# A change to a kernel

A Trainium2 kernel in Tile. Each change is traced through the code before it is run; then its result is given, and at the end why.

## The inputs

From the reference program:

~~~python
D_MODEL = 2048
BATCH = 1
SEQ = 256
DEPTH = 2
GRID_W = 64
CTX_LEN = 256
MIX_WIDTH = D_MODEL
A_HEAD_DIM = 128
A_WIDTH = D_MODEL // 2
A_HEADS = A_WIDTH // A_HEAD_DIM
B_HEADS = 4
B_VAL_WIDTH = D_MODEL // 2
B_VAL_DIM = B_VAL_WIDTH // B_HEADS
B_KEY_WIDTH = B_VAL_WIDTH // 2
B_KEY_DIM = B_KEY_WIDTH // B_HEADS
GATE_RANK = 16
GLA_GATE_TEMP = 16.0
C_HEAD_DIM = 128
C_HEADS = D_MODEL // (2 * C_HEAD_DIM)
C_VAL_DIM = 2 * C_HEAD_DIM
Q_BLOCK = 128
CHUNK = 32
ROPE_BASE = 10000.0
EPS = 1e-6
N_EVEN = (DEPTH + 1) // 2
N_ODD = DEPTH // 2
EVEN_IN_WIDTH = 4 * A_WIDTH + 2 * B_KEY_WIDTH + B_VAL_WIDTH + 2 * GATE_RANK + MIX_WIDTH
ODD_IN_WIDTH = 4 * MIX_WIDTH
kernel_name = "hybrid_hgrn2_gla_diffattn_dit"
_drawn_inputs = setup_inputs
def setup_inputs(seed: int = 0) -> dict:
    key = jax.random.key(seed)
    ks = jax.random.split(key, 20)
    f32 = jnp.float32
    D = D_MODEL
    def nrm(k, shape, scale):
        return jax.random.normal(k, shape, f32) * scale
    return {
        "x": nrm(ks[0], (BATCH, SEQ, D), 1.0),
        "c": nrm(ks[1], (BATCH, D), 1.0),
        "ctx": nrm(ks[2], (BATCH, CTX_LEN, D), 1.0),
        "c_ctx": nrm(ks[3], (D,), 1.0),
        "norm_gain": 1.0 + nrm(ks[4], (DEPTH, D), 0.02),
        "w_ada": nrm(ks[5], (DEPTH, D, 3 * D), 0.5 * D ** -0.5),
        "b_ada": nrm(ks[6], (DEPTH, 3 * D), 0.02),
        "lb_logits": nrm(ks[7], (DEPTH + 1, A_WIDTH), 0.1),
        "w_in_even": nrm(ks[8], (N_EVEN, D, EVEN_IN_WIDTH), D ** -0.5),
        "w_a2": nrm(ks[9], (N_EVEN, 2, GATE_RANK, B_KEY_WIDTH), GATE_RANK ** -0.5),
        "b_a2": nrm(ks[10], (N_EVEN, 2, B_KEY_WIDTH), 0.1),
        "a_out_gain": 1.0 + nrm(ks[11], (N_EVEN, A_HEAD_DIM), 0.02),
        "b_out_gain": 1.0 + nrm(ks[12], (N_EVEN, B_VAL_DIM), 0.02),
        "w_out_even": nrm(ks[13], (N_EVEN, MIX_WIDTH, D), MIX_WIDTH ** -0.5),
        "w_in_odd": nrm(ks[14], (N_ODD, D, ODD_IN_WIDTH), D ** -0.5),
        "q_norm_gain": 1.0 + nrm(ks[15], (N_ODD, C_HEAD_DIM), 0.02),
        "k_norm_gain": 1.0 + nrm(ks[16], (N_ODD, C_HEAD_DIM), 0.02),
        "lambda_qk": nrm(ks[17], (N_ODD, 4, C_HEAD_DIM), 0.1),
        "c_out_gain": 1.0 + nrm(ks[18], (N_ODD, C_VAL_DIM), 0.02),
        "w_out_odd": nrm(ks[19], (N_ODD, MIX_WIDTH, D), MIX_WIDTH ** -0.5),
    }
def setup_inputs(seed=0):
    import zlib
    import numpy as np
    out = dict(_drawn_inputs(seed))
    spreads = {}
    factors = {'norm_gain': 7.25,
     'lb_logits': 8.0,
     'b_a2': 8.0,
     'a_out_gain': 8.0,
     'b_out_gain': 8.0,
     'q_norm_gain': 8.0,
     'k_norm_gain': 8.0,
     'c_out_gain': 8.0}
    for name, (base, spread) in spreads.items():
        noise = np.random.default_rng([zlib.crc32(name.encode()), seed]).standard_normal(out[name].shape)
        drawn = base * np.exp(spread * noise) if base else spread * noise
        out[name] = __import__('jax').numpy.asarray(drawn.astype(out[name].dtype))
    for name, factor in factors.items():
        out[name] = (out[name] * factor).astype(out[name].dtype)
    return out
~~~

## The kernel

This version passes the check below. Parts that the changes do not touch are left out, as marked.

~~~python
import math
from contextlib import ExitStack, nullcontext
import concourse.bass as bass
import concourse.tile as tile
from concourse import mybir
from concourse._compat import with_exitstack
F32 = mybir.dt.float32
F32R = mybir.dt.float32r
BF16 = mybir.dt.bfloat16
I32 = mybir.dt.int32
AF = mybir.ActivationFunctionType
ALU = mybir.AluOpType
AX = mybir.AxisListType
PSUM = bass.MemoryType.PSUM
P = 128
D = 2048
KT = D // P
T = 512
NL = 256
SUB = 32
EPS = 1e-6
LAM_INIT = 0.8 - 0.6 * math.exp(-0.3 * 1)
ATT_SCALE = 128 ** -0.5
V_GAIN = 0
V_BADA = V_GAIN + 2 * KT
V_LB = V_BADA + 2 * 48
V_BA2 = V_LB + 24
V_AG = V_BA2 + 8
V_BG = V_AG + 1
V_QG = V_BG + 2
V_KG = V_QG + 1
V_LAM = V_KG + 1
V_CG = V_LAM + 4
NV = V_CG + 2
CHUNKS = ((0,), (1,), (2, 3), (4, 5), (6, 7), (8, 9), (10, 11), (12, 13), (14, 15))
WAVE_BUFS = 1
SQ_TAGS = ("wh", "wl", "ar", "wh", "wl", "ar", "wh", "wl")
SQ_ENDS = (3, 7, 11, 13, 14, 15)
ADA_BUFS = 8
DOT_BUFS = 3
FILL = ((), tuple((p, 2) for p in range(6)), (), ((0, 4),), ((2, 6),), ((3, 8),), ((4, 8),), ((5, 8),), ((0, 8),))
GLA_WAITS = (4, 2, 2, 3)
NORM_WAITS = {"k": 2, "q": 3}
ATT_WAITS = (6, 2, 3, 2, 2, 2)
RAW_BUFS = 3
WH_BUFS = 3
WL_BUFS = 3
LNEXP = "natural_log_exp_and_others"
SCR_ODD = 6
U_GATE = 84
Y_GATE = 11
Y_STOP = 16
RATES = (0.3, 1.0, 0.4, 1.2, 1.5)
def view(t, off, *dims):
    return bass.AP(t.tensor, t.offset + off, [tuple(t.ap[0])] + [tuple(d) for d in dims])
@with_exitstack
def dit_two_layers(ctx: ExitStack, tc, xT, cc, crow, vecs, w_as, w_as3, w_ad, w_ab, w_wv, w_wq, w_e, w_zz, w_a2, w_eo, w_o, w_oo,
                   consts, rope, masks, outT):
    nc = tc.nc
    pe, act, dve, pool = nc.tensor, nc.scalar, nc.vector, nc.gpsimd
    cp = ctx.enter_context(tc.tile_pool(name="const", bufs=1))
    hp = ctx.enter_context(tc.tile_pool(name="h", bufs=1))
    rp = ctx.enter_context(tc.tile_pool(name="res", bufs=1))
    wp = ctx.enter_context(tc.tile_pool(name="w", bufs=3))
    accp = ctx.enter_context(tc.tile_pool(name="acc", bufs=4, space=PSUM))
    auxp = ctx.enter_context(tc.tile_pool(name="aux", bufs=4, space=PSUM))
    def acc(name):
        return accp.tile([P, T], F32, tag="acc", name=name)
    def aux(name):
        return auxp.tile([P, T], F32, tag="aux", name=name)
    sc = cp.tile([P, KT, 2], F32, name="sc")
    nc.sync.dma_start(sc, cc)
    vec = cp.tile([P, NV], F32, name="vec")
    nc.sync.dma_start(vec, vecs)
    cst = cp.tile([P, 258], F32, name="cst")
    nc.sync.dma_start(cst, consts)
    ident = cst[:, 0:128]
    ones = cst[:, 128:256]
    sel = cst[:, 256:258]
    msk = cp.tile([P, 160], I32, name="msk")
    ones_r = cp.tile([P, P], F32R, name="ones_r")
    act.copy(ones_r, ones)
    epsc = cp.tile([P, 1], F32, name="epsc")
    pool.memset(epsc, EPS)
    mod = cp.tile([P, 2, 48, 2], F32, name="mod")
    gs = cp.tile([P, 2, KT, 2], F32, name="gs")
    part = cp.tile([P, 64, 2, 2], F32, name="part")
    rstd = cp.tile([P, T], F32, name="rstd")
    pace, lows = [None], [None]
    def split(src, dst_hi, dst_lo, eng=None):
        act.copy(dst_hi, src)
        r = (eng or dve).tensor_sub(dst_lo, src, dst_hi.bitcast(F32))
        lows[0] = r.ins
        if eng is None:
            pace[0] = r.ins
    def sum_squares(ps, srcs, width, sqs, hi, lo, wait=2):
        for i, (src, sq) in enumerate(zip(srcs, sqs)):
            act.activation(sq, src, AF.Square)
            if i:
                dve.tensor_tensor(sqs[0], sqs[0], sq, ALU.add)
        act.copy(hi.bitcast(F32R), sqs[0])
        dve.scalar_tensor_tensor(lo.bitcast(F32R), sqs[0], EPS * len(srcs), hi, ALU.add, ALU.subtract)
        yield wait
        pe.matmul(ps[:, :width], ones_r, hi.bitcast(F32R), start=True, stop=False)
        pe.matmul(ps[:, :width], ones_r, lo.bitcast(F32R), start=False, stop=True)
    def load(src, name):
        raw = wp.tile([P, 1024], F32, tag="raw", name=name, bufs=RAW_BUFS)
        n = src.shape[-1]
        nc.sync.dma_start(raw[:, :n], src)
        return raw[:, :n]
    def load_split(src, name, eng=None, raw=None):
        raw = load(src, "raw" + name) if raw is None else raw
        n = raw.shape[-1]
        wh = wp.tile([P, 1024], F32R, tag="wh", name="wh" + name, bufs=WH_BUFS)[:, :n]
        wl = wp.tile([P, 1024], F32R, tag="wl", name="wl" + name, bufs=WL_BUFS)[:, :n]
        split(raw, wh, wl, eng)
        return wh, wl
    live = []
    def tick(n=1):
        for _ in range(n):
            for t in list(live):
                t[1] -= 1
                if t[1] == 0:
                    live.remove(t)
                    start(t[0])
    def start(g):
        n = next(g, "end")
        if n != "end":
            live.append([g, n or 2])
    def flush():
        while live:
            tick()
    def gains(layer, k0, n):
        g = gs[:, layer, k0:k0 + n, :]
        dve.tensor_scalar(g, mod[:, layer, KT + k0:KT + k0 + n, :], 1.0, None, ALU.add)
        dve.tensor_tensor(g, g, view(vec, V_GAIN + layer * KT + k0, (1, n), (0, 2)), ALU.mult)
    def bada(layer, f0, n, ncond):
        return view(vec, V_BADA + layer * 48 + f0, (1, n), (0, ncond))
    table = {"set": None, "last": None}
    def fn(name, out, in_, func, **kw):
        if table["last"] is None:
            r = act.activation(out, in_, func, **kw)
        elif name == LNEXP and table["set"] != LNEXP:
            with tc.issue_after(table["last"]):
                pre = act.preload_act_table_set(LNEXP)
            with tc.issue_after(pre.ins):
                r = act.activation(out, in_, func, **kw)
        else:
            with tc.issue_after(table["last"]):
                r = act.activation(out, in_, func, **kw)
        table["last"], table["set"] = r.ins, name
    def refine(r, ss_ps, n, width, t):
        dve.scalar_tensor_tensor(t[:, :width], ss_ps[:, :width], -0.5 / n, r[:, :width], ALU.mult, ALU.mult)
        dve.tensor_tensor(t[:, :width], t[:, :width], r[:, :width], ALU.mult)
        dve.scalar_tensor_tensor(r[:, :width], t[:, :width], 1.5, r[:, :width], ALU.add, ALU.mult)
    def rstd_from(ss_ps, n, width, name, scr, tag="scr", bufs=3, eps=None):
        r = scr.tile([P, T], F32, tag=tag, name=name, bufs=bufs)
        fn(LNEXP, r[:, :width], ss_ps[:, :width], AF.Ln, scale=1.0 / n, bias=0.0 if eps is None else eps)
        fn(LNEXP, r[:, :width], r[:, :width], AF.Exp, scale=-0.5)
        return r
    hb, hh, hl, xt = [None] * KT, [None] * KT, [None] * KT, [None] * KT
    segs = (slice(0, NL), slice(NL, T))
    def new_h(layer, k):
        hb[k] = hp.tile([P, 2, T], F32R, tag=f"h{k}", name=f"h{layer}_{k}")
        hh[k], hl[k] = hb[k][:, 0, :], hb[k][:, 1, :]
    def make_h(layer, k, c, t, rstd):
        seg, shift = segs[c], mod[:, layer, k, c:c + 1]
        dve.scalar_tensor_tensor(t, xt[k][:, seg], gs[:, layer, k, c:c + 1], rstd[:, seg], ALU.mult, ALU.mult)
        made[0] = act.activation(hh[k][:, seg], t, AF.Identity, bias=shift).ins
        dve.scalar_tensor_tensor(hl[k][:, seg], t, shift, hh[k][:, seg].bitcast(F32), ALU.add, ALU.subtract)
    made, partial = [None], {}
    def proj(units, c0, width, name, h_hi=None, h_lo=None, part=None, k1=KT, eng=None, early=None, raw=None):
        a, b = h_hi or hh, h_lo or hl
        sofar, k0 = partial.get(part, (None, 0))
        ps = (acc if k1 == KT else aux)(name)
        for half in range(2):
            ks, ke = max(k0, 8 * half), min(k1, 8 * half + 8)
# ... lines 178 to 183 left out
            for k in range(ks, ke):
# ... lines 185 to 188 left out
                pe.matmul(ps[:, :width], w2, x1, start=False, stop=(k == k1 - 1))
                if k1 == KT and width == T and k == (ks + ke) // 2 - 1:
                    tick()
            if k1 == KT:
                tick()
        if k1 < KT:
            home = rp if part < 2 or k0 else early
            new = sofar if sofar is not None and part < 2 else home.tile(
                [P, T], F32, tag=f"r{8 + part}", name=f"part{part}_{k1}")
            partial[part] = (new, k1)
        if sofar is not None:
            out = new if k1 < KT else sofar
            dve.tensor_tensor(out, ps, sofar, ALU.add)
# ... lines 202 to 205 left out
    def proj_lat(units, name, hb2):
        ps = acc(name)
        both = ps.rearrange("p (a b) -> p a b", a=2)
        for half in range(2):
# ... lines 210 to 216 left out
            if half:
                pe.matmul(both, w1, hb2[k], start=False, stop=True)
            tick()
        return ps[:, :NL], ps[:, NL:T]
    def v_mms(pss, wh, wl, ks, ts=range(4)):
        for t in ts:
            for kk, k in enumerate(ks):
                w1, w2 = wh[:, kk * T:(kk + 1) * T], wl[:, kk * T:(kk + 1) * T]
                x1, x2 = hh[k][:, t * P:(t + 1) * P], hl[k][:, t * P:(t + 1) * P]
                pe.matmul(pss[t], x1, w1, start=(k == 0), stop=False)
                pe.matmul(pss[t], x1, w2, start=False, stop=False)
                r = pe.matmul(pss[t], x2, w1, start=False, stop=(k == KT - 1))
        return r.ins
    def vgroup(units, name):
        pss = [acc(f"{name}_{t}") for t in range(4)]
        for u in range(8):
            wh, wl = load_split(units[u], f"{name}_{u}")
            for ts in ((0, 1), (2, 3)):
                v_mms(pss, wh, wl, (2 * u, 2 * u + 1), ts)
                tick()
        return pss
    with tc.tile_pool(name="startup", bufs=1) as sp:
        c32 = sp.tile([P, KT, 32], F32, name="c32")
        pool.memset(c32, 0.0)
        fn("silu", c32[:, :, 0:2], sc, AF.Silu)
        b1g = sp.tile([P, KT], F32, name="b1g")
        dve.tensor_scalar(b1g, vec[:, V_BADA + KT:V_BADA + 2 * KT], 1.0, None, ALU.add)
        dve.tensor_tensor(b1g, b1g, vec[:, V_GAIN:V_GAIN + KT], ALU.mult)
        sb0 = sp.tile([P, 2, D], F32, name="sb0")
        def spread(c):
            for j in range(4):
                ps = (aux if j == 3 else acc)(f"sb0_{c}_{j}")
                for i in range(4):
                    pe.matmul(ps[:, i * P:(i + 1) * P], view(c32, (4 * j + i) * 32 + c, (0, P)), ident,
                                  start=True, stop=True)
                dve.tensor_copy(sb0[:, c, j * T:(j + 1) * T], ps)
        for c in range(2):
            spread(c)
        ada = {}
        queue, done = [None], dict(FILL[1])
        def fetch(dst, src):
            with tc.issue_after(queue[0]) if queue[0] is not None else nullcontext():
                queue[0] = nc.sync.dma_start(dst, src).ins
        def loads(ch, u0, u1):
            if ch > last:
                return
            n = len(on_pe(ch)) * P
            ad, ap = ada.setdefault(ch, ([], []))
            for part in ("ap", "ad") if ch == 2 else ("ad", "ap"):
                for h in range(2 if part == "ad" and u0 and len(CHUNKS[ch]) > 1 else 0):
                    ad.append(sp.tile([P, 1024], F32, tag="ar", name=f"ad{ch}_{h}", bufs=DOT_BUFS))
                    fetch(ad[h], w_ad[ch - 2, h])
                for u in range(u0, u1 if part == "ap" else u0):
                    ap.append(sp.tile([P, 768], F32, tag="ap", name=f"ap{ch}_{u}", bufs=ADA_BUFS)[:, :2 * n])
                    fetch(ap[u], (w_as if ch < 2 else w_as3)[8 * (ch if ch < 2 else ch - 2) + u])
        def dots(ch):
            if len(CHUNKS[ch]) == 1:
                return None
            pd = sp.tile([P, 2, 2], F32, tag="pd", name=f"pd{ch}", bufs=2)
            for h, raw in enumerate(ada[ch][0]):
                junk = sp.tile([P, 1024], BF16, tag="scr", name=f"aj{ch}_{h}", bufs=3)
                for c, dst in ((0, junk), (1, raw)):
                    dve.scalar_tensor_tensor(dst, raw, 1.0, sb0[:, c, h * 1024:(h + 1) * 1024], ALU.mult, ALU.mult,
                                             accum_out=pd[:, h, c:c + 1])
            return pd
        def on_pe(ch):
            return [(f, k) for f in (1, 0) for k in CHUNKS[ch]][:3]
        def rows(ch, mx, u0, u1):
            n = len(on_pe(ch)) * P
            for u in range(u0, u1):
                raw = ada[ch][1][u]
                for i in range(2):
                    k = u * 2 + i
                    g = 32 * (k % 4)
                    r = pe.matmul(mx[g:g + 32, :n], c32[:, k, :], raw[:, i * n:(i + 1) * n],
                                  start=(k < 4), stop=(k >= 12), tile_position=(0, g))
            return r.ins
        def mods(ch, mx, pd):
            tiles = on_pe(ch)
            n = len(tiles)
            rs = sp.tile([P, T], F32, tag="rs", name=f"rs{ch}")
            with tc.issue_after(squares[13]) if ch == 0 else nullcontext():
                act.copy(rs[:, :n * P], mx[:, :n * P])
            with tc.issue_after(sums[3]) if ch == 0 else nullcontext():
                for i in range(n):
                    pe.transpose(mx[:, i * P:(i + 1) * P], rs[:, i * P:(i + 1) * P], ident)
            m4 = sp.tile([P, 4, 2], F32, tag="m4", name=f"m4_{ch}")
            dve.tensor_reduce(m4[:, :n, :], view(mx, 0, (128, n), (1, 2), (32, 4)), AX.X, ALU.add)
            for i, (f, k) in enumerate(tiles):
                src = m4[:, i, :]
                if f == 0:
                    dve.tensor_scalar(mod[:, 0, k, :], src, vec[:, V_BADA + k:V_BADA + k + 1], None, ALU.add)
                else:
                    dve.tensor_scalar(gs[:, 0, k, :], src, vec[:, V_GAIN + k:V_GAIN + k + 1], b1g[:, k:k + 1],
                                      ALU.mult, ALU.add)
            if pd is not None:
                k = CHUNKS[ch][1]
                dve.scalar_tensor_tensor(mod[:, 0, k, :], pd[:, 0, :], vec[:, V_BADA + k:V_BADA + k + 1], pd[:, 1, :],
                                         ALU.add, ALU.add)
        def normed(ch):
            for k in CHUNKS[ch]:
                dve.tensor_tensor(xt[k], xt[k], rstd, ALU.mult)
        def make_h0(ch):
            for k in CHUNKS[ch]:
                new_h(0, k)
                if ch < 2:
                    for c in range(2):
                        make_h(0, k, c, sp.tile([P, T], F32, tag="scr", name=f"ht0_{k}_{c}", bufs=3)[:, :NL], rstd)
                    continue
                t = sp.tile([P, T], F32, tag="scr", name=f"ht0_{k}", bufs=3)
                for c in range(2):
                    act.activation(t[:, segs[c]], xt[k][:, segs[c]], AF.Identity, bias=mod[:, 0, k, c:c + 1],
                                   scale=gs[:, 0, k, c:c + 1])
                made[0] = act.copy(hh[k], t).ins
                dve.tensor_sub(hl[k], t, hh[k].bitcast(F32))
        def wave_load(ch):
            k0, nk = CHUNKS[ch][0], len(CHUNKS[ch])
            raws = []
            for what, src, n in (("wv", w_wv, T), ("wq", w_wq, 256)):
                raws.append(wp.tile([P, 1024], F32, tag="raw", name=f"raw{what}{ch}", bufs=RAW_BUFS)[:, :nk * n])
                fetch(raws[-1], src[k0 // 2][:, (k0 % 2) * n:(k0 % 2 + nk) * n])
            return raws
        def fill_load(ch, p, k1):
            k0 = done.get(p, 0)
            done[p] = k1
            raw = wp.tile([P, 1024], F32, tag="raw", name=f"rawfill{ch}", bufs=RAW_BUFS)[:, :(k1 - k0) * P]
            fetch(raw, w_e[U_GATE + 2 * p][:, k0 * P:k1 * P])
            return raw
        def wave_split(ch, raws):
            out = []
            for what, n, raw in zip(("wv", "wq"), (T, 256), raws):
                wh, wl = [sp.tile([P, 2 * n], F32R, tag=f"{what}{x}", name=f"{what}{x}{ch}",
                                  bufs=WAVE_BUFS)[:, :raw.shape[-1]] for x in "hl"]
                split(raw, wh, wl, dve)
                out.append((wh, wl))
            return out
        def wave_q(ch, w2h, w2l):
            for i in range(2):
                for kk, k in enumerate(CHUNKS[ch]):
                    o = kk * 256 + i * P
                    w1, w2 = w2h[:, o:o + P], w2l[:, o:o + P]
                    pe.matmul(wq[i], w1, hh[k], start=(k == 0), stop=False)
                    pe.matmul(wq[i], w1, hl[k], start=False, stop=False)
                    pe.matmul(wq[i], w2, hh[k], start=False, stop=(k == KT - 1))
        last = len(CHUNKS) - 1
        ss0 = aux("ss0")
        for k in range(KT):
            t = rp.tile([P, T], F32, tag=f"r{(k + 8) % KT}", name=f"x0_{k}")
            fetch(t, xT[k])
            xt[k] = t
            if k == 7:
                loads(0, 0, 8)
        raws = wave_load(0)
        loads(1, 0, 4)
        loads(1, 4, 8)
        early = [sp.tile([P, 1024], F32, tag="ar", name=f"early{i}", bufs=DOT_BUFS) for i in range(2)]
        early = [early[i // 4][:, i % 4 * 256:(i % 4 + 1) * 256] for i in range(len(FILL[1]))]
        for (p, _), raw in zip(FILL[1], early):
            fetch(raw, w_e[U_GATE + 2 * p][:, :256])
        squares, sums, group = [], [], []
        for k in range(KT):
            if k % 2 == 0:
                sq = (sp if k // 2 in (2, 5) else wp).tile([P, 2, T], F32, tag=SQ_TAGS[k // 2], name=f"sq0_{k}", bufs=3)
            group.append(sq[:, k % 2, :])
            with tc.issue_after(squares[-1]) if k else nullcontext():
                squares.append(act.activation(group[-1], xt[k], AF.Square).ins)
            if len(group) > 1:
                dve.tensor_tensor(group[0], group[0], group[-1], ALU.add)
            if k in SQ_ENDS:
                sums.append(pe.matmul(ss0, ones, group[0], start=(k == 3), stop=(k == KT - 1)).ins)
                group = []
            if k == 7:
                mx = aux("mx0")
                rows(0, mx, 0, 8)
        nc.sync.dma_start(msk, masks)
        fn(LNEXP, rstd, ss0, AF.Ln, scale=1.0 / D, bias=epsc)
        fn(LNEXP, rstd, rstd, AF.Exp, scale=-0.5)
        with tc.issue_after(table["last"]):
            wn = wave_split(0, raws)
        wv = [acc(f"wv{t}") for t in range(4)]
        wq = [aux(f"wq{t}") for t in range(2)]
        pd = None
        for ch in range(last + 1):
            if ch:
                wvw, wqw = wn
                mx = aux(f"mx{ch}")
                with tc.issue_after(lows[0]):
                    pd = dots(ch)
                with tc.issue_after(sums[-1]) if ch == 1 else nullcontext():
                    r = rows(ch, mx, 0, 4)
                fills = early if ch == 1 else [fill_load(ch, p, k1) for p, k1 in FILL[ch]]
                loads(ch + 1, 0, 4)
                raws = wave_load(ch)
                with tc.issue_after(r):
                    r = v_mms(wv, *wvw, CHUNKS[ch - 1])
                with tc.issue_after(r):
                    r = rows(ch, mx, 4, 8)
                loads(ch + 1, 4, 8)
            mods(ch, mx, pd)
            make_h0(ch)
            if ch == 0:
                first_h = made[0]
            else:
                with tc.issue_after(made[0]):
                    wn = wave_split(ch, raws)
            if 0 < ch < last:
                normed(ch + 1)
            if ch:
                with tc.issue_after(r):
                    wave_q(ch - 1, *wqw)
            for i, (p, k1) in enumerate(FILL[ch]):
                with tc.issue_after(first_h) if ch == 1 else nullcontext():
                    proj(w_e[U_GATE + 2 * p:U_GATE + 2 * p + 2], 0, T, f"fill{p}_{k1}", part=p, k1=k1, early=sp,
                         raw=fills[i])
        wvw, wqw = wn
        v_mms(wv, *wvw, CHUNKS[last])
        wave_q(last, *wqw)
    with tc.tile_pool(name="evenlong", bufs=1) as lp:
        def load_cond(half):
            sb = lp.tile([P, 2, 1024], F32, tag="sb", name=f"sb{half}")
            for c in range(2):
                o = c * D + half * 1024
                nc.sync.dma_start(sb[:, c, :], crow[:, o:o + 1024].broadcast_to([P, 1024]))
            for c in range(2):
                fn("silu", sb[:, c, :], sb[:, c, :], AF.Silu)
            return sb
        def ada_dot(pool_, src, name, sb, outs, bufs):
            raw = pool_.tile([P, 1024], F32, tag="ar", name=f"ar{name}", bufs=bufs)
            nc.sync.dma_start(raw, src)
            for i, (c, o) in enumerate(outs):
                if i + 1 < len(outs):
                    dst = lp.tile([P, 1024], BF16, tag="aj", name=f"aj{name}")
                else:
                    dst = raw
                with tc.issue_after(pace[0]) if pool_ is lp else nullcontext():
                    dve.scalar_tensor_tensor(dst, raw, 1.0, sb[:, c, :], ALU.mult, ALU.mult, accum_out=o)
        with tc.tile_pool(name="even", bufs=1) as ep:
            smask = ep.tile([P, 1056], BF16, name="smask")
            pool.memset(smask, 1.0)
            pool.memset(view(smask, 0, (33, 32)), 0.0)
            gmask = ep.tile([P, 40], F32, name="gmask")
            pool.memset(gmask, 1.0)
            pool.memset(view(gmask, 0, (5, 8)), 0.0)
            Dz = ep.tile([P, 4, SUB], F32, name="Dz")
            pool.memset(Dz, 0.0)
            def finish_part(layer, f0, p0, conds):
                c0, nco = conds[0], len(conds)
                o = mod[:, layer, f0:f0 + 16, c0:c0 + nco]
                dve.tensor_tensor(o, part[:, p0:p0 + 16, 0, c0:c0 + nco], part[:, p0:p0 + 16, 1, c0:c0 + nco], ALU.add)
                dve.tensor_tensor(o, o, bada(layer, f0, 16, nco), ALU.add)
            def bg_ada():
                for h in range(2):
                    sb = load_cond(h)
                    for i in range(64):
                        conds = (1,) if i >= 48 else (0, 1)
                        ada_dot(lp, w_ab[h, i], f"b{h}_{i}", sb, [(c, part[:, i, h, c:c + 1]) for c in conds], 5)
                        if h == 1 and i == 15:
                            finish_part(0, 32, 0, (0, 1))
                        if h == 1 and i == 31:
                            finish_part(1, 0, 16, (0, 1))
                        if h == 1 and i == 47:
                            finish_part(1, 16, 32, (0, 1))
                            gains(1, 0, KT)
                        if h == 1 and i == 63:
                            finish_part(1, 32, 48, (1,))
                        yield
            rate = [0.0]
            def bg_rated():
                due = 0.0
                g = bg_ada()
                while True:
                    due += rate[0]
                    while due >= 1.0:
                        due -= 1.0
                        if next(g, "end") == "end":
                            return
                    yield
            start(bg_rated())
            lb = ep.tile([P, 8], F32, name="lb")
            olb = ep.tile([P, 8], F32, name="olb")
            nolb = ep.tile([P, 8], F32, name="nolb")
            lbt = ep.tile([P, 24], F32, name="lbt")
            lg = vec[:, V_LB:V_LB + 24]
            dve.tensor_tensor(lb, lg[:, 0:8], lg[:, 8:16], ALU.max)
            dve.tensor_tensor(lb, lb, lg[:, 16:24], ALU.max)
            dve.tensor_tensor(view(lbt, 0, (8, 3), (1, 8)), view(vec, V_LB, (8, 3), (1, 8)),
                              view(lb, 0, (0, 3), (1, 8)), ALU.subtract)
            fn(LNEXP, lbt, lbt, AF.Exp)
# ... lines 505 to 513 left out
            def new_lap(nm):
                lap = ep.tile([P, 2, 16, 33], F32, tag="lap", name=f"lap{nm}")
                pool.memset(view(lap, 0, (33, 32)), 0.0)
                return lap
            def decays(nm, lap, escale):
                lf = lap.rearrange("p a b c -> p (a b c)")
                dve.tensor_tensor_scan(lf, smask, lf, 0.0, ALU.mult, ALU.add)
                Pt = ep.tile([P, 40], F32, tag="Pt", name=f"Pt{nm}")
# ... lines 522 to 524 left out
                X = ep.tile([P, 200], F32, tag="X", name=f"X{nm}", bufs=2)
# ... lines 526 to 530 left out
            def factors(nm, lap, escale):
                EP = ep.tile([P, 2, T], F32, tag="EP", name=f"EP{nm}")
                EN = ep.tile([P, 2, T], F32, tag="EN", name=f"EN{nm}")
                cum = view(lap, 1, (527, 2), (33, 16), (1, 32))
                fn(LNEXP, EN.rearrange("p a (b c) -> p a b c", c=32), cum, AF.Exp, scale=-escale)
                fn(LNEXP, EP.rearrange("p a (b c) -> p a b c", c=32), cum, AF.Exp, scale=escale)
                return EP, EN
            def keys(qk, EP, EN, X):
                dve.tensor_tensor(EN[:, 0, :], EN[:, 0, :], qk[:, 0, :], ALU.mult)
                dve.tensor_tensor(EP[:, 1, :], EP[:, 1, :], qk[:, 2, :], ALU.mult)
                pool.tensor_tensor(view(qk, 0, (128, 3), (32, 4), (1, 32)), view(EN, 0, (128, 3), (32, 4), (1, 32)),
                                   view(X, 4, (25, 3), (5, 4), (0, 32)), ALU.mult)
                pool.tensor_tensor(view(qk, 2 * T, (128, 4), (32, 4), (1, 32)),
                                   view(EP, T, (128, 4), (32, 4), (1, 32)),
                                   view(X, 100, (25, 4), (1, 4), (0, 32)), ALU.mult)
            def gla(nm, qk, lap, EP, EN, X, vt, vc, dv, gcol, ridx):
                Q = ep.tile([P, 4, 5, P], F32, tag="Q", name=f"Q{nm}")
# ... lines 548 to 559 left out
                Az = ep.tile([P, T], F32, tag="Az", name=f"Az{nm}")
# ... lines 561 to 589 left out
                S2 = ep.tile([P, 2, 256], F32, tag="S2", name=f"S2{nm}")
# ... lines 591 to 623 left out
                Qf = ep.tile([P, 4, 5, P], F32, tag="Q", name=f"sq{nm}").rearrange("p a b c -> p (a b c)")
                ss = aux(f"ss{nm}")
                sqs = [ep.tile([P, T], F32, tag="scr", name=f"sqs{nm}_{h}", bufs=3) for h in range(nh)]
                yield from sum_squares(ss, ops, T, sqs, Qf[:, 0:T], Qf[:, T:2 * T], GLA_WAITS[3])
                rstd = rstd_from(ss, dv, T, f"rstd{nm}", ep)
                for h in range(nh):
                    res[ridx + h] = rp.tile([P, T], F32, tag=f"r{ridx + h}", name=f"o_{ridx + h}")
                    dve.scalar_tensor_tensor(res[ridx + h], ops[h], vec[:, gcol + h:gcol + h + 1], rstd,
                                             ALU.mult, ALU.mult)
            def evac_v(pss, name):
                vt = ep.tile([P, 4, T], F32, tag="vt", name=f"vt{name}")
                for t in range(4):
                    if t % 2:
                        dve.tensor_copy(vt[:, t, :], pss[t])
                    else:
                        act.copy(vt[:, t, :], pss[t])
                return vt
            def a_decay(nm, hd, qk):
                lap = new_lap(nm)
                o1, o2, l1 = olb[:, hd:hd + 1], nolb[:, hd:hd + 1], lb[:, hd:hd + 1]
                fn("ln", view(lap, 1, (528, 2), (33, 16), (1, 32)),
                               view(qk, 0, (2 * T, 2), (32, 16), (1, 32)), AF.Ln, scale=o1, bias=l1)
                fv = view(qk, 0, (2 * T, 2), (1, T))
                dve.tensor_scalar(fv, fv, o2, o1, ALU.mult, ALU.add)
                X = decays(nm, lap, 1.0)
                EP, EN = factors(nm, lap, 1.0)
                keys(qk, EP, EN, X)
                return lap, X, EP, EN
            def a_q(qk, psq):
                fn("sigmoid", qk[:, 1, :], psq, AF.Sigmoid)
                dve.tensor_tensor(qk[:, 1, :], qk[:, 1, :], psq, ALU.mult)
# ... lines 655 to 657 left out
            for hd in range(8):
# ... lines 659 to 665 left out
                if hd == 0:
                    psf, psb = wq
                    qk = ep.tile([P, 3, T], F32, tag="qk", name=f"qk{nm}")
# ... lines 669 to 674 left out
                else:
                    psf = proj(w_e[u:u + 2], 0, T, f"f{nm}")
                    qk = ep.tile([P, 3, T], F32, tag="qk", name=f"qk{nm}")
# ... lines 678 to 686 left out
            for half in range(2):
                raw = load(w_zz[half], f"rzz{half}")
                wh = wp.tile([P, 1024], F32R, tag="wh", name=f"zh{half}", bufs=WH_BUFS)
# ... lines 690 to 699 left out
            zz = rp.tile([P, T], F32, tag="r15", name="zz")
            w2s = rp.tile([P, 4, P], F32, tag="r14", name="w2s")
            nc.sync.dma_start(w2s, w_a2)
            act.copy(zz, psz)
            def gate(m):
                rate[0] = RATES[3] if m < Y_STOP else 0.0
                ps = proj(w_e[U_GATE + 2 * m:U_GATE + 2 * m + 2], 0, T, f"g0_{m}", part=m)
                sg = ep.tile([P, T], F32, tag="scr", name=f"sg0_{m}", bufs=3)
                fn("silu", sg, ps, AF.Silu)
                dve.tensor_tensor(res[m], res[m], sg, ALU.mult)
            for hd in range(4):
# ... lines 711 to 718 left out
                for d in range(2):
# ... lines 720 to 723 left out
                    mn = ep.tile([P, T], F32, tag="scr", name=f"mn{nm}_{d}", bufs=3)
                    ab = ep.tile([P, T], F32, tag="scr", name=f"ab{nm}_{d}", bufs=3)
# ... lines 726 to 732 left out
                X = decays(nm, lap, 1.0 / 16.0)
                psk = proj(w_e[u:u + 2], 0, T, f"k{nm}")
                qk = ep.tile([P, 3, T], F32, tag="qk", name=f"qk{nm}")
                act.copy(qk[:, 0, :], psk)
                dve.tensor_copy(qk[:, 2, :], psk)
                EP, EN = factors(nm, lap, 1.0 / 16.0)
# ... lines 739 to 747 left out
            def place_y(tag, shape, ks):
                t = ep.tile([P] + shape, F32R, tag=tag, name=f"y{tag}")
                for i, k in enumerate(ks):
                    yh[k], yl[k] = t[:, 2 * i, :], t[:, 2 * i + 1, :]
# ... lines 752 to 762 left out
            for k in range(8, KT):
                yb = hp.tile([P, 2, T], F32R, tag=f"h{k}", name=f"y{k}")
# ... lines 765 to 767 left out
            sb7 = hp.tile([P, 2, T], F32, tag="h7", name="ss1")
            ss1 = sb7[:, 0, :]
            def residual(m, ps, c):
                t = xt[m]
                dve.scalar_tensor_tensor(t[:, segs[c]], ps[:, segs[c]], mod[:, 0, 32 + m, c:c + 1], t[:, segs[c]],
                                         ALU.mult, ALU.add)
            for m in range(KT):
                xt[m] = rp.tile([P, T], F32, tag=f"r{m}", name=f"x1_{m}")
# ... lines 776 to 783 left out
                else:
                    sq = ep.tile([P, T], F32, tag="scr", name=f"sq1_{m}", bufs=3)
# ... lines 786 to 807 left out
    with tc.tile_pool(name="odd", bufs=1) as op:
        def make_h1(k, c):
            if c == 0:
                new_h(1, k)
            if c == 0 and k < 4:
                t = early[:, k // 2, segs[k % 2]]
            else:
                t = op.tile([P, T], F32, tag="scr", name=f"ht1_{k}_{c}", bufs=SCR_ODD)[:, :NL]
            make_h(1, k, c, t, rstd)
        early = hp.tile([P, 2, T], F32, tag="h6", name="ht1")
        vps = [acc(f"vo0_{t}") for t in range(4)]
        held = []
# ... lines 820 to 832 left out
        rp_t = op.tile([P, 512], F32, name="ropeT")
        nc.sync.dma_start(rp_t, rope)
        cosT, sinT = rp_t[:, 0:256], rp_t[:, 256:512]
        lam = op.tile([P, 1], F32, name="lam")
        cg = op.tile([P, 2], F32, name="cg")
        lmt = op.tile([P, 2], F32, name="lmt")
# ... lines 839 to 848 left out
        def rope_split(pr, src, s, name, width):
            sw = op.tile([P, 2, NL], F32, tag="sw", name=f"sw{name}{pr}", bufs=2)
            for g in range(4):
                a, b = slice(32 * g, 32 * g + 32), slice(32 * (g ^ 1), 32 * (g ^ 1) + 32)
                sn = sinT[a, :].rearrange("p (a b) -> p a b", a=1).broadcast_to([32, 2, NL])
                dve.tensor_tensor(sw[b], s[a], sn, ALU.mult)
            dve.tensor_tensor(s, s, cs_b, ALU.mult)
            dve.tensor_tensor(s, s, sw, ALU.add)
            b = op.tile([P, 2, 2, width], F32R, tag=name + "b", name=f"{name}b{pr}")
            split(src, b[:, 0], b[:, 1])
            return b[:, 0], b[:, 1]
        def normed(pr, st, name, i, ps, width, gcol):
            key = name + "n"
            if i == 0:
                st[key] = op.tile([P, 2, width], F32, tag=key, name=f"{key}{pr}")
            raw = st[key][:, i, :]
            if width == T:
                act.copy(raw, ps)
            else:
                act.copy(raw, ps[0])
                dve.tensor_tensor(raw, ps[1], raw, ALU.add)
            sq, hi, lo = [op.tile([P, T], F32, tag="scr", name=f"s{x}{name}{pr}_{i}", bufs=SCR_ODD)[:, :width]
                          for x in "qhl"]
            ss = aux(f"ss{name}{pr}_{i}")
            yield from sum_squares(ss, [raw], width, [sq], hi, lo, NORM_WAITS[name])
            r = rstd_from(ss, P, width, f"r{name}{pr}_{i}", op, "scr", SCR_ODD)
            refine(r, ss, P, width, op.tile([P, T], F32, tag="scr", name=f"rt{name}{pr}_{i}", bufs=SCR_ODD))
            dve.scalar_tensor_tensor(raw, raw, vec[:, gcol:gcol + 1], r[:, :width], ALU.mult, ALU.mult)
            if i == 1:
                src = st[key]
                s = src[:, :, NL:T] if name == "k" else src
                st[name] = rope_split(pr, src, s, name, width)
        def attend(pr, st, vh, vl):
            yield ATT_WAITS[0]
            (kh, kl), (qh, ql) = st["k"], st["q"]
            pT = op.tile([P, 2, 4, NL], F32R, tag="pT", name=f"pT{pr}")
            pTh, pTl = pT[:, 0], pT[:, 1]
            pms = []
            for qt in range(2):
                qs = slice(qt * P, (qt + 1) * P)
                pm = op.tile([P, 2, T], F32, tag="pm", name=f"pm{pr}_{qt}", bufs=2)
                pms.append(pm)
                sm = op.tile([P, 4], F32, tag="st", name=f"st{pr}_{qt}", bufs=2)
# ... lines 892 to 905 left out
            for qt in range(2):
# ... lines 907 to 911 left out
                yield ATT_WAITS[3 + qt]
            op_ps = aux(f"oo{pr}")
            for h in range(2):
                o = op_ps[:, h * NL:(h + 1) * NL]
# ... lines 916 to 920 left out
            sq, hi, lo = [op.tile([P, T], F32, tag="scr", name=f"s{x}o{pr}", bufs=SCR_ODD) for x in "qhl"]
            hs = [slice(h * NL, (h + 1) * NL) for h in range(2)]
            ss = aux(f"sso{pr}")
            yield from sum_squares(ss, [op_ps[:, x] for x in hs], NL, [sq[:, x] for x in hs], hi[:, :NL], lo[:, :NL], ATT_WAITS[5])
            r = rstd_from(ss, 256, NL, f"ro{pr}", op, "scr", SCR_ODD)
            for h in range(2):
                m = 2 * pr + h
# ... lines 928 to 933 left out
        for pr in range(8):
            if pr % 2 == 0:
                if pr:
                    vps = vgroup(w_o[u:u + 8], f"vo{pr}")
                    u += 8
                vb = op.tile([P, 2, 4, T], F32R, tag="vb", name=f"vb{pr}")
# ... lines 940 to 943 left out
            for i in range(2):
                ps = proj(w_o[u:u + 2], 0, T, f"k1_{pr}_{i}")
                u += 2
                start(normed(pr, st, "k", i, ps, T, V_KG))
            for i in range(2):
                ps = proj_lat(w_o[u:u + 2], f"q1_{pr}_{i}", hlat)
                u += 2
                start(normed(pr, st, "q", i, ps, NL, V_QG))
            start(attend(pr, st, vh, vl))
        yb = [None] * KT
        def place_y(tag, ks):
            t = op.tile([P, 2, len(ks) * NL], F32R, tag=tag, name=f"z{tag}")
            for i, k in enumerate(ks):
                yb[k] = t[:, :, i * NL:(i + 1) * NL]
        for m in range(KT):
            g1, g2 = proj_lat(w_o[u:u + 2], f"g1_{m}", hlat)
            u += 2
            sg = op.tile([P, T], F32, tag="scr", name=f"sg1_{m}", bufs=SCR_ODD)
# ... lines 962 to 974 left out
        for m in range(KT):
            xl = xt[m][:, NL:T]
            for o in proj_lat(w_oo[2 * m:2 * m + 2], f"o1_{m}", yb):
                dve.scalar_tensor_tensor(xl, o, mod[:, 1, 32 + m, 1:2], xl, ALU.mult, ALU.add)
            nc.scalar.dma_start(outT[m], xl)
def _pack(np, inp):
    f = np.float32
    def mt(w, c0):
        w = w[:, c0:c0 + P].reshape(KT, P, P).transpose(1, 0, 2)
        return [w[:, 0:8].reshape(P, 1024), w[:, 8:16].reshape(P, 1024)]
    def vg(w, c0):
        w = w[:, c0:c0 + T].reshape(KT, P, T).transpose(1, 0, 2)
        return [w[:, 2 * u:2 * u + 2].reshape(P, 1024) for u in range(8)]
    xa = np.concatenate([inp["ctx"][0], inp["x"][0]], axis=0)
    xT = xa.T.reshape(KT, P, T)
    cc = np.stack([inp["c_ctx"], inp["c"][0]], axis=-1).reshape(KT, P, 2).transpose(1, 0, 2)
    cols = lambda a: a.reshape(-1, P).T
    vecs = np.concatenate([
        cols(inp["norm_gain"]), cols(inp["b_ada"]), cols(inp["lb_logits"]), cols(inp["b_a2"][0]),
        cols(inp["a_out_gain"]), cols(inp["b_out_gain"]), cols(inp["q_norm_gain"]), cols(inp["k_norm_gain"]),
        cols(inp["lambda_qk"][0]), cols(inp["c_out_gain"])], axis=1)
    crow = np.concatenate([inp["c_ctx"], inp["c"][0]])[None, :]
    def ft(l, f):
        w = inp["w_ada"][l][:, f * P:(f + 1) * P].T
        return [w[:, 0:1024], w[:, 1024:2048]]
    def shifts(tiles):
        w = np.concatenate([inp["w_ada"][0][:, t * P:(t + 1) * P] for t in tiles], axis=1)
        n = w.shape[1]
        return w.reshape(8, 2, P, n).transpose(0, 2, 1, 3).reshape(8, P, 2 * n)
    w_as = np.concatenate([shifts([KT + k, k]) for k, in CHUNKS[:2]])
    w_as3 = np.concatenate([shifts([KT + k, KT + k + 1, k]) for k, _ in CHUNKS[2:]])
    w_ad = np.stack([np.stack(ft(0, k)) for _, k in CHUNKS[2:]])
    order = [(0, 32 + i) for i in range(16)] + [(1, i) for i in range(48)]
    w_ab = np.stack([np.stack([ft(l, t)[h] for l, t in order]) for h in range(2)])
    we = inp["w_in_even"][0]
    w_wv = np.stack(vg(we, 3072))
    wq = np.concatenate([we[:, b:b + P] for b in (1024, 2048)], axis=1)
    w_wq = wq.reshape(8, 2, P, 256).transpose(0, 2, 1, 3).reshape(8, P, 512)
    units = []
    for g in range(2):
# ... lines 1015 to 1024 left out
    for m in range(KT):
        units += mt(we, 6176 + m * P)
    w_e = np.stack(units)
    z = np.zeros((D, P), f)
    z[:, 0:16] = we[:, 6144:6160]
    z[:, 32:48] = we[:, 6144:6160]
    z[:, 64:80] = we[:, 6160:6176]
    z[:, 96:112] = we[:, 6160:6176]
    w_zz = np.stack(mt(z, 0))
    w_a2 = np.zeros((P, 4, P), f)
    for d in range(2):
        for r in (64 * d, 64 * d + 32):
            w_a2[r:r + 16] = inp["w_a2"][0, d].reshape(16, 4, P)
    w_eo = np.stack([x for m in range(KT) for x in mt(inp["w_out_even"][0], m * P)])
    wo = inp["w_in_odd"][0]
    units = []
# ... lines 1041 to 1047 left out
    for m in range(KT):
        units += mt(wo, 6144 + m * P)
    w_o = np.stack(units)
    w_oo = np.stack([x for m in range(KT) for x in mt(inp["w_out_odd"][0], m * P)])
    pos = np.arange(NL)
    pos_r, pos_c = (pos // 64).astype(f), (pos % 64).astype(f)
# ... lines 1054 to 1066 left out
    masks = np.zeros((P, 160), np.int32)
    masks[:, 0:128] = ~((s // SUB == t // SUB) & (s > t))
    masks[:, 128:160] = (s % SUB) >= np.arange(SUB)[None, :]
    return dict(xT=xT, cc=cc, crow=crow, vecs=vecs, w_as=w_as, w_as3=w_as3, w_ad=w_ad, w_ab=w_ab, w_wv=w_wv, w_wq=w_wq, w_e=w_e, w_zz=w_zz,
                w_a2=w_a2, w_eo=w_eo, w_o=w_o, w_oo=w_oo, consts=consts, rope=rope, masks=masks)
def kernel(**inputs):
    import numpy as np
    import concourse.bacc as bacc
    from concourse.bass_utils import run_bass_kernel_spmd
    nc = bacc.Bacc("TRN2", target_bir_lowering=False, num_devices=1, dynamic_dma_scratch_size=1024)
    packed = _pack(np, {k: np.asarray(v) for k, v in inputs.items()})
    arrays, args = {}, []
    for name, a in packed.items():
        a = np.ascontiguousarray(a)
        arrays[f"in_{name}"] = a
        args.append(nc.dram_tensor(f"in_{name}", a.shape, mybir.dt.from_np(a.dtype), kind="ExternalInput").ap())
    args.append(nc.dram_tensor("out_T", (KT, P, NL), F32, kind="ExternalOutput").ap())
    with tile.TileContext(nc) as tc:
        dit_two_layers(tc, *args)
    r = run_bass_kernel_spmd(nc, [arrays], core_ids=[0])
    o = np.asarray(r.results[0]["out_T"])
    return np.ascontiguousarray(o.reshape(D, NL).T).reshape(1, NL, D)
~~~

## The check

Each version is built for the chip and then run in the instruction-level simulator with its race detector on. The run must end, and the outputs must be finite and agree with the reference within bounds. A version can fail by a data race, a semaphore race, a deadlock, NaN or inf, wrong values, a read of memory that it has not written, or a refusal by the build. The simulator fills memory that was never written with NaN and refuses most reads of bytes that still belong to an earlier tile. Tile gives a tile its slot at its first write; tiles of one tag take their slots in the order in which the code first writes them, while other ready work may be reordered; a deadlock over slots is found when the kernel is built.

## Change 1, to the kernel above

~~~diff
--- before.py
+++ after.py
@@ -36,8 +36,8 @@
 WAVE_BUFS = 1
 SQ_TAGS = ("wh", "wl", "ar", "wh", "wl", "ar", "wh", "wl")
 SQ_ENDS = (3, 7, 11, 13, 14, 15)
-ADA_BUFS = 8
-DOT_BUFS = 3
+ADA_BUFS = 11
+EARLY_BUFS = 2
 FILL = ((), tuple((p, 2) for p in range(6)), (), ((0, 4),), ((2, 6),), ((3, 8),), ((4, 8),), ((5, 8),), ((0, 8),))
 GLA_WAITS = (4, 2, 2, 3)
 NORM_WAITS = {"k": 2, "q": 3}
@@ -54,7 +54,7 @@
 def view(t, off, *dims):
     return bass.AP(t.tensor, t.offset + off, [tuple(t.ap[0])] + [tuple(d) for d in dims])
 @with_exitstack
-def dit_two_layers(ctx: ExitStack, tc, xT, cc, crow, vecs, w_as, w_as3, w_ad, w_ab, w_wv, w_wq, w_e, w_zz, w_a2, w_eo, w_o, w_oo,
+def dit_two_layers(ctx: ExitStack, tc, xT, cc, crow, vecs, w_as, w_as4, w_ab, w_wv, w_wq, w_e, w_zz, w_a2, w_eo, w_o, w_oo,
                    consts, rope, masks, outT):
     nc = tc.nc
     pe, act, dve, pool = nc.tensor, nc.scalar, nc.vector, nc.gpsimd
@@ -242,16 +242,6 @@
         b1g = sp.tile([P, KT], F32, name="b1g")
         dve.tensor_scalar(b1g, vec[:, V_BADA + KT:V_BADA + 2 * KT], 1.0, None, ALU.add)
         dve.tensor_tensor(b1g, b1g, vec[:, V_GAIN:V_GAIN + KT], ALU.mult)
-        sb0 = sp.tile([P, 2, D], F32, name="sb0")
-        def spread(c):
-            for j in range(4):
-                ps = (aux if j == 3 else acc)(f"sb0_{c}_{j}")
-                for i in range(4):
-                    pe.matmul(ps[:, i * P:(i + 1) * P], view(c32, (4 * j + i) * 32 + c, (0, P)), ident,
-                                  start=True, stop=True)
-                dve.tensor_copy(sb0[:, c, j * T:(j + 1) * T], ps)
-        for c in range(2):
-            spread(c)
         ada = {}
         queue, done = [None], dict(FILL[1])
         def fetch(dst, src):
@@ -261,37 +251,23 @@
             if ch > last:
                 return
             n = len(on_pe(ch)) * P
-            ad, ap = ada.setdefault(ch, ([], []))
-            for part in ("ap", "ad") if ch == 2 else ("ad", "ap"):
-                for h in range(2 if part == "ad" and u0 and len(CHUNKS[ch]) > 1 else 0):
-                    ad.append(sp.tile([P, 1024], F32, tag="ar", name=f"ad{ch}_{h}", bufs=DOT_BUFS))
-                    fetch(ad[h], w_ad[ch - 2, h])
-                for u in range(u0, u1 if part == "ap" else u0):
-                    ap.append(sp.tile([P, 768], F32, tag="ap", name=f"ap{ch}_{u}", bufs=ADA_BUFS)[:, :2 * n])
-                    fetch(ap[u], (w_as if ch < 2 else w_as3)[8 * (ch if ch < 2 else ch - 2) + u])
-        def dots(ch):
-            if len(CHUNKS[ch]) == 1:
-                return None
-            pd = sp.tile([P, 2, 2], F32, tag="pd", name=f"pd{ch}", bufs=2)
-            for h, raw in enumerate(ada[ch][0]):
-                junk = sp.tile([P, 1024], BF16, tag="scr", name=f"aj{ch}_{h}", bufs=3)
-                for c, dst in ((0, junk), (1, raw)):
-                    dve.scalar_tensor_tensor(dst, raw, 1.0, sb0[:, c, h * 1024:(h + 1) * 1024], ALU.mult, ALU.mult,
-                                             accum_out=pd[:, h, c:c + 1])
-            return pd
+            ap = ada.setdefault(ch, [])
+            for u in range(u0, u1):
+                ap.append(sp.tile([P, 1024], F32, tag="ap", name=f"ap{ch}_{u}", bufs=ADA_BUFS)[:, :2 * n])
+                fetch(ap[u], (w_as if ch < 2 else w_as4)[8 * (ch if ch < 2 else ch - 2) + u])
         def on_pe(ch):
-            return [(f, k) for f in (1, 0) for k in CHUNKS[ch]][:3]
+            return [(f, k) for f in (1, 0) for k in CHUNKS[ch]]
         def rows(ch, mx, u0, u1):
             n = len(on_pe(ch)) * P
             for u in range(u0, u1):
-                raw = ada[ch][1][u]
+                raw = ada[ch][u]
                 for i in range(2):
                     k = u * 2 + i
                     g = 32 * (k % 4)
                     r = pe.matmul(mx[g:g + 32, :n], c32[:, k, :], raw[:, i * n:(i + 1) * n],
                                   start=(k < 4), stop=(k >= 12), tile_position=(0, g))
             return r.ins
-        def mods(ch, mx, pd):
+        def mods(ch, mx):
             tiles = on_pe(ch)
             n = len(tiles)
             rs = sp.tile([P, T], F32, tag="rs", name=f"rs{ch}")
@@ -309,10 +285,6 @@
                 else:
                     dve.tensor_scalar(gs[:, 0, k, :], src, vec[:, V_GAIN + k:V_GAIN + k + 1], b1g[:, k:k + 1],
                                       ALU.mult, ALU.add)
-            if pd is not None:
-                k = CHUNKS[ch][1]
-                dve.scalar_tensor_tensor(mod[:, 0, k, :], pd[:, 0, :], vec[:, V_BADA + k:V_BADA + k + 1], pd[:, 1, :],
-                                         ALU.add, ALU.add)
         def normed(ch):
             for k in CHUNKS[ch]:
                 dve.tensor_tensor(xt[k], xt[k], rstd, ALU.mult)
@@ -369,14 +341,14 @@
         raws = wave_load(0)
         loads(1, 0, 4)
         loads(1, 4, 8)
-        early = [sp.tile([P, 1024], F32, tag="ar", name=f"early{i}", bufs=DOT_BUFS) for i in range(2)]
+        early = [sp.tile([P, 1024], F32, tag="ar", name=f"early{i}", bufs=EARLY_BUFS) for i in range(2)]
         early = [early[i // 4][:, i % 4 * 256:(i % 4 + 1) * 256] for i in range(len(FILL[1]))]
         for (p, _), raw in zip(FILL[1], early):
             fetch(raw, w_e[U_GATE + 2 * p][:, :256])
         squares, sums, group = [], [], []
         for k in range(KT):
             if k % 2 == 0:
-                sq = (sp if k // 2 in (2, 5) else wp).tile([P, 2, T], F32, tag=SQ_TAGS[k // 2], name=f"sq0_{k}", bufs=3)
+                sq = (sp if k // 2 in (2, 5) else wp).tile([P, 2, T], F32, tag=SQ_TAGS[k // 2], name=f"sq0_{k}", bufs=EARLY_BUFS if k // 2 in (2, 5) else 3)
             group.append(sq[:, k % 2, :])
             with tc.issue_after(squares[-1]) if k else nullcontext():
                 squares.append(act.activation(group[-1], xt[k], AF.Square).ins)
@@ -395,13 +367,10 @@
             wn = wave_split(0, raws)
         wv = [acc(f"wv{t}") for t in range(4)]
         wq = [aux(f"wq{t}") for t in range(2)]
-        pd = None
         for ch in range(last + 1):
             if ch:
                 wvw, wqw = wn
                 mx = aux(f"mx{ch}")
-                with tc.issue_after(lows[0]):
-                    pd = dots(ch)
                 with tc.issue_after(sums[-1]) if ch == 1 else nullcontext():
                     r = rows(ch, mx, 0, 4)
                 fills = early if ch == 1 else [fill_load(ch, p, k1) for p, k1 in FILL[ch]]
@@ -412,7 +381,7 @@
                 with tc.issue_after(r):
                     r = rows(ch, mx, 4, 8)
                 loads(ch + 1, 4, 8)
-            mods(ch, mx, pd)
+            mods(ch, mx)
             make_h0(ch)
             if ch == 0:
                 first_h = made[0]
@@ -1002,8 +971,7 @@
         n = w.shape[1]
         return w.reshape(8, 2, P, n).transpose(0, 2, 1, 3).reshape(8, P, 2 * n)
     w_as = np.concatenate([shifts([KT + k, k]) for k, in CHUNKS[:2]])
-    w_as3 = np.concatenate([shifts([KT + k, KT + k + 1, k]) for k, _ in CHUNKS[2:]])
-    w_ad = np.stack([np.stack(ft(0, k)) for _, k in CHUNKS[2:]])
+    w_as4 = np.concatenate([shifts([KT + k, KT + k + 1, k, k + 1]) for k, _ in CHUNKS[2:]])
     order = [(0, 32 + i) for i in range(16)] + [(1, i) for i in range(48)]
     w_ab = np.stack([np.stack([ft(l, t)[h] for l, t in order]) for h in range(2)])
     we = inp["w_in_even"][0]
@@ -1067,7 +1035,7 @@
     masks = np.zeros((P, 160), np.int32)
     masks[:, 0:128] = ~((s // SUB == t // SUB) & (s > t))
     masks[:, 128:160] = (s % SUB) >= np.arange(SUB)[None, :]
-    return dict(xT=xT, cc=cc, crow=crow, vecs=vecs, w_as=w_as, w_as3=w_as3, w_ad=w_ad, w_ab=w_ab, w_wv=w_wv, w_wq=w_wq, w_e=w_e, w_zz=w_zz,
+    return dict(xT=xT, cc=cc, crow=crow, vecs=vecs, w_as=w_as, w_as4=w_as4, w_ab=w_ab, w_wv=w_wv, w_wq=w_wq, w_e=w_e, w_zz=w_zz,
                 w_a2=w_a2, w_eo=w_eo, w_o=w_o, w_oo=w_oo, consts=consts, rope=rope, masks=masks)
 def kernel(**inputs):
     import numpy as np
~~~

### Trace

1. The hunks, in order.
 - Constants: `ADA_BUFS` goes 8 to 11; `DOT_BUFS = 3` goes; `EARLY_BUFS = 2` is new.
 - Signature: `w_as3`, `w_ad` leave and `w_as4` enters.
 - `sb0` and `spread` go, with their `acc`/`aux` PSUM tiles.
 - `loads`: no `ad` tiles in tag `ar`; tag `ap` tiles grow from 768 to 1024 floats; `ada[ch]` becomes a plain list.
 - `dots` goes, with tag `pd` and the `aj` tiles of tag `scr`.
 - `on_pe` loses `[:3]`, so a pair chunk has four tiles; `rows` indexes `ada[ch][u]`.
 - `mods` loses `pd` and the second shift's addition.
 - `early0`, `early1` and the squares `sq0_4`, `sq0_10` stay in tag `ar` of `sp`, now with 2 slots.
 - Main loop: the `dots` call goes and `mods(ch, mx)` is called.
 - `_pack`: `w_as4` replaces `w_as3` and `w_ad`, in the returned dict too.

2. Names and argument order. The kernel receives `*args` in dict order. The new dict runs `vecs, w_as, w_as4, w_ab, w_wv, ...` and the signature runs `vecs, w_as, w_as4, w_ab, w_wv, ...`. They agree. `ft` is still used by `w_ab`, and no printed line still names `sb0`, `pd`, `w_ad` or `DOT_BUFS`.

3. Does the packed column order match `on_pe`? For `ch = 2`, `CHUNKS[2] = (2, 3)` and `on_pe` gives (1,2), (1,3), (0,2), (0,3). `shifts([KT + k, KT + k + 1, k, k + 1])` packs scale 2, scale 3, shift 2, shift 3. The index `8 * (ch - 2) + u` runs from 0 to 55 for `ch` 2 to 8, and seven pair chunks give 56 blocks. Each block is `[128, 2 * 512]`, and the slice `[:, :2 * n]` of a 1024-wide tile is the whole tile. For `ch` 0 and 1, n = 256 and the slice is 512 wide. The shapes agree.

4. Are the wider PSUM operations legal? `mx` is `[P, 512]` fp32, which is 2 KiB. The Trainium skill's page on PSUM states that one matmul output fits one bank of 512 fp32 columns, so `mx[g:g+32, :512]` fits exactly. Each of the four row groups starts at `k < 4` in its own 32-partition quadrant g = 0, 32, 64, 96, and that page gives the zero region as bank times quadrants written, so the starts do not clear one another. `rs` is 512 wide; four transposes fill columns 0 to 511. `m4` is `[P, 4, 2]`, n = 4 fills it, and the view's largest offset is 3*128 + 1 + 3*32 = 481. All in range.

5. Who now writes `mod[:, 0, 3, :]`, formerly written through `pd`? The loop `for i, (f, k) in enumerate(tiles)` reaches i = 3 with (0, 3) and writes it from `m4[:, 3, :]` plus `vec[:, V_BADA + 3]`. `make_h0` reads it afterwards. The values hold.

6. Space in `sp`, per partition. Added: `ap` goes from 8 * 3072 = 24576 to 11 * 4096 = 45056 bytes, which is +20480. Removed: `sb0`, 2 * 2048 * 4 = 16384, and one `ar` slot, 4096, together 20480, plus the small `pd` slots. Tag `scr` keeps its 2048-byte size, since a 512-wide fp32 tile equals a 1024-wide bf16 one. The pool does not grow.

7. Slots of tag `ap`: `loads(0, 0, 8)` takes 8 of 11 and `loads(1, ...)` wants 8 more, so `ap1_3` waits for `ap0_0`, read by `rows(0, mx, 0, 8)`. Those matmuls need `c32`, `ap0` and the bank `mx0`. They do not need the later fetches, so the `fetch` chain can reach `early0` and `early1`.

8. Slots of tag `ar`. The printed users are, in code order of first write:
 - `early0`, by `fetch(raw, ...)` for i = 0 to 3;
 - `early1`, by the fetches for i = 4 and 5;
 - `sq0_4`, by the Square at k = 4 (`k // 2 = 2`, `SQ_TAGS[2] = "ar"`, pool `sp`);
 - `sq0_10`, by the Square at k = 10.
 With three slots, the first three tiles each had one and `sq0_10` reused a slot once an earlier holder was released. With `EARLY_BUFS = 2` the two `early` tiles take both slots, and `sq0_4` must wait until one is released.

9. When is `early0` released? Its readers are the fills at `ch == 1`: `fills = early if ch == 1`, then `proj(..., raw=fills[i])` under `tc.issue_after(first_h)`. The body of `proj` is partly left out, but `raw` is meant for `load_split`, whose `split` performs `act.copy(dst_hi, src)`. `first_h` is `made[0]`, an `act.activation` from `make_h`, on the same engine, so that copy is queued behind it.

10. Can `first_h` run without `sq0_4`? At `ch == 0` `make_h` reads a `t` computed with `rstd[:, seg]`. `rstd` comes from `fn(LNEXP, rstd, ss0, AF.Ln, ...)`, and `ss0` is complete only with the matmul at k = 15. The matmul at k = 7 reads `group[0]`, which is `sq0_4[:, 0, :]`, summed over k = 4 to 7. Moreover `tc.issue_after(squares[-1])` chains every later Square behind the k = 4 one. No other path supplies `rstd`.

11. Could another order avoid it? If `sq0_4` were first written before `early1`, the squares would have a slot. Tile, however, first-writes the tiles of one tag in code order, and the fetches of both `early` tiles stand before the squares loop. The only other exit is an earlier release of `early1`, but its readers (fills p = 4 and 5) carry the same `issue_after(first_h)`. The circle is closed: Square k = 4 waits for an `early` release, that for a fill, that for `first_h`, that for `rstd`, that for Square k = 4.

12. Remaining place: dropping `spread` only frees PSUM banks early, and `lows` still serves nothing that needs a value before `split` sets it.

13. Weighing: numbers, shapes, banks and space all close. The slot circle in tag `ar` holds on every schedule, since code order fixes which tiles own the two slots. The forecast is a deadlock over slots, found when the kernel is built, before any value is produced.

Verdict before the run: it deadlocks (chance of passing: 4 in 100).

### Result

The version deadlocked.

~~~text
DeadlockException: Deadlock detected!
Tile sq0_4_184 (needed by I-185, InstActivation from kernel.py::354) is waiting for a slot of tag 'ar' of pool 'startup' (bufs=2); all of that tag's slots are held by early0_166, early1_167.
Tile ap2_3_281 (needed by I-282, InstDMACopy from kernel.py::249) is waiting for a slot of tag 'ap' of pool 'startup' (bufs=11); all of that tag's slots are held by ap1_0_150, ap1_1_152, ap1_2_154, ap1_3_156, ap1_4_158, ap1_5_160, ap1_6_162, ap1_7_164, ap2_0_275, ap2_1_277, ap2_2_279.
Tile w2s_4123 (needed by I-4124, InstDMACopy from kernel.py::671) is waiting for a slot of tag 'r14' of pool 'res' (bufs=1); all of that tag's slots are held by x0_6_110.
If the tiles on a line above must be live at the same time, raise bufs= for their tag or give some of them another tag.
  line 1052, in kernel: with tile.TileContext(nc) as tc:
~~~

## Trying a fix

Step 11 closes this circle: `sq0_4` (I-185) finds both `ar` slots, bufs=2, held by `early0` and `early1`. The `ap2_3` and `w2s` lines are waits behind it. A third `ar` slot is needed; giving back one equal `ap` slot pays its 4096 bytes.

~~~diff
--- before.py
+++ after.py
@@ -37,6 +37,6 @@
 SQ_TAGS = ("wh", "wl", "ar", "wh", "wl", "ar", "wh", "wl")
 SQ_ENDS = (3, 7, 11, 13, 14, 15)
-ADA_BUFS = 11
-EARLY_BUFS = 2
+ADA_BUFS = 10
+EARLY_BUFS = 3
 FILL = ((), tuple((p, 2) for p in range(6)), (), ((0, 4),), ((2, 6),), ((3, 8),), ((4, 8),), ((5, 8),), ((0, 8),))
 GLA_WAITS = (4, 2, 2, 3)
~~~

`sq0_4` gets the third slot, and `sq0_10` reuses it after the matmul at k = 7, without any `early` release. The `startup` total stays as in the failing build, which got as far as scheduling. With 10 `ap` slots, `ap1_2` waits for `rows(0, ...)` and `ap2_2` for `rows(1, ...)`, both reachable; the kernel before the change managed with 8. What remains is that the four-tile values have not yet been run. Chance of passing: 90 in 100.

The patched version passed the check.

The run confirms that a third `ar` slot lets the build finish, and that the four-tile modulation rows give values within bounds; the patched version was not run on a chip. The patch cures the fault for the check. It gives up one of the three `ap` slots that the change added. Letting `sq0_4` and `sq0_10` use other storage would be another place to mend, which no run tested.

## Why change 1 failed

Tiles of one tag are first written in code order, so a tile deadlocks when all of its tag's slots are held by earlier tiles that are released only after its own write. The check's statement of that order, together with the fetches standing before the squares loop, decides the case. Before the change, `DOT_BUFS = 3` gave the first square tile in tag `ar` a slot that no early fetch needed.

On a chip. The build stops while the instructions are being ordered, so no program exists and nothing reaches a chip.

The trace in hindsight. Steps 8 to 10 and the circle that ends step 11 decided it, and they hold. Two remarks in step 11 are loose. Writing `sq0_4` before `early1` would not be enough by itself: if `early1` were still written before `sq0_10`, the two `early` tiles would hold both slots when `sq0_10` needs one. An earlier release of `early0` would also have been an exit, but its fills (p = 0 to 3) carry the same `issue_after(first_h)`.

Step 9 leaned on the left-out body of `proj` for the reader of `raw`; the message's holders agree with it. The result settles step 7's point that `rows(0, ...)` could go ahead: the eleven `ap` holders are `ap1_0` to `ap1_7` and `ap2_0` to `ap2_2`, so every `ap0` slot had been released. The patched version also bears out steps 3 to 5, since the packing, the four-tile `mx` and the new `mod` writer stay unchanged in it.

To carry over. When a change lowers the slot count of a tag shared by tiles of different purposes, list the tag's tiles in order of first write. For each one that must wait, check that the release it waits for does not itself depend on that tile's write.
